# A change to a kernel

A Trainium2 kernel in raw Bass. Each change is traced through the code before it is run; then its result is given, and at the end why.

## The inputs

From the reference program:

~~~python
D_MODEL = 1024
BATCH = 1
SEQ = 128
DEPTH = 2
DEC_BATCH = 1
DEC_SEQ = 512
PAST_LEN = 128
GRID_W = 64
ROPE_THETA = 10000.0
NORM_EPS = 1e-6
Q_BLOCK = 128
NEG_INF = -1e30
DIFF_HEADS = 4
DIFF_QK_DIM = 64
DIFF_V_DIM = 2 * DIFF_QK_DIM
MLA_HEADS = 8
MLA_Q_RANK = 384
MLA_KV_RANK = 256
MLA_NOPE_DIM = 64
MLA_ROPE_DIM = 32
MLA_V_DIM = 64
AB_IN_SIZES = (DIFF_HEADS * 2 * DIFF_QK_DIM, DIFF_HEADS * 2 * DIFF_QK_DIM, DIFF_HEADS * DIFF_V_DIM,
               MLA_Q_RANK, MLA_KV_RANK, MLA_ROPE_DIM)
AB_IN = sum(AB_IN_SIZES)
AB_OUT = DIFF_HEADS * DIFF_V_DIM + MLA_HEADS * MLA_V_DIM
SWA_HEADS = 16
SWA_KV_HEADS = 4
SWA_GROUP = SWA_HEADS // SWA_KV_HEADS
SWA_HEAD_DIM = 64
WINDOW = 128
SWA_OUT = SWA_HEADS * SWA_HEAD_DIM
SWA_IN = SWA_OUT + 2 * SWA_KV_HEADS * SWA_HEAD_DIM
N_EXPERTS = 16
N_GROUPS = 4
EXPERTS_PER_GROUP = N_EXPERTS // N_GROUPS
TOP_K = 2
D_EXPERT = 256
N_AB_LAYERS = (DEPTH + 1) // 2
N_SWA_LAYERS = DEPTH // 2
F32 = jnp.float32
~~~

The reference program's inputs, by name, type and shape:

~~~text
x_prompt: float32 [1, 128, 1024]
x_sample: float32 [1, 512, 1024]
cache_diff_k: float32 [1, 1, 128, 4, 2, 64]
cache_diff_v: float32 [1, 1, 128, 4, 128]
cache_mla_ckv: float32 [1, 1, 128, 256]
cache_mla_krope: float32 [1, 1, 128, 32]
cache_swa_k: float32 [1, 1, 128, 4, 64]
cache_swa_v: float32 [1, 1, 128, 4, 64]
c: float32 [1, 1024]
c_ctx: float32 [1024]
ada_w: float32 [2, 1024, 6144]
ada_b: float32 [2, 6144]
norm1_g: float32 [2, 1024]
norm2_g: float32 [2, 1024]
final_norm_g: float32 [1024]
ab_w_in: float32 [1, 1024, 2208]
diff_lambda: float32 [1, 4, 64]
diff_subln_g: float32 [1, 128]
mla_q_norm_g: float32 [1, 384]
mla_w_qb: float32 [1, 384, 768]
mla_kv_norm_g: float32 [1, 256]
mla_w_kvb: float32 [1, 256, 1024]
ab_w_out: float32 [1, 1024, 1024]
swa_w_in: float32 [1, 1024, 1536]
swa_sink: float32 [1, 16]
swa_w_out: float32 [1, 1024, 1024]
router_w: float32 [1024, 16]
router_bias: float32 [16]
moe_w_gate: float32 [2, 16, 1024, 256]
moe_w_up: float32 [2, 16, 1024, 256]
moe_w_down: float32 [2, 16, 256, 1024]
~~~

## The kernel

This version passes the check below. Parts that the changes do not touch are left out, as marked.

~~~python
import math
from contextlib import ExitStack
import numpy as np
import concourse.bass as bass
from concourse import mybir
F32 = mybir.dt.float32
I32 = mybir.dt.int32
ALU = mybir.AluOpType
ACT = mybir.ActivationFunctionType
AX_X = mybir.AxisListType.X
P = 128
D = 1024
KC = D // P
MT = 5
PROMPT = 4
KT = 6
CACHE_KT, PROMPT_KT = 4, 5
# ... lines 18 to 22 left out
NG, EPG = 4, 4
# ... lines 24 to 28 left out
KB = 256
# ... lines 30 to 60 left out
def attention_units(l):
    heads = [("diff", h) for h in range(8)] + [("mla", h) for h in range(8)] if l == 0 else \
        [("swa", h) for h in range(16)]
    units = []
    for p in range(len(heads) // 2):
        for m in range(MT):
            for kind, h in heads[2 * p:2 * p + 2]:
                if m == PROMPT:
                    kts = [PROMPT_KT]
                elif kind == "swa":
# ... lines 71 to 73 left out
                units.append((kind, m, h, kts))
    return units
def pieces(kts):
    out = []
    for j, t in enumerate(kts):
# ... lines 79 to 83 left out
def build(nc, x_prompt, x_sample, cache_diff_k, cache_diff_v, cache_mla_ckv, cache_mla_krope, cache_swa_k,
# ... lines 85 to 88 left out
    with ExitStack() as ctx:
        def sb(name, shape, dt=F32):
            return ctx.enter_context(nc.sbuf_tensor(name, shape, dt))
        def sem(name):
            return ctx.enter_context(nc.semaphore(name))
        def per_layer(name):
            return [sem(f"{name}_l{l}") for l in range(2)]
        def scratch(name, shape, dt=F32):
            return nc.dram_tensor(name, shape, dt, kind="Internal").ap()
        class Repeated:
            def __init__(self, name, total):
                self.sem, self.total = sem(name), total
            def at(self, l, n):
                return l * self.total + n
        ps = ctx.enter_context(nc.psum_tensor("ps", [P, 8, 512], F32))
        X = sb("x_rows", [P, MT * D])
        H = sb("region_h", [P, 20 * KB])
        A = sb("region_a", [P, 80 * KB])
# ... lines 107 to 110 left out
        def view(region, at, *dims):
            v = region[:, at:at + int(np.prod(dims))]
            names = "abcd"[:len(dims)]
            if len(dims) > 1:
                v = v.rearrange(f"p ({' '.join(names)}) -> p {' '.join(names)}", **dict(zip(names[1:], dims[1:])))
            return v
# ... lines 117 to 123 left out
        w_in = view(A, 0, KC, AB_IN)
        qaT = view(A, KC * AB_IN, 4, MT * P)
        qbT = view(A, 0, MH, MT * P)
        kbT = view(A, 20 * KB, MH, NKEY)
        vb = view(A, 44 * KB, KT, 512)
        w_swa = view(A, 0, KC, SWA_IN)
        w_swao = view(A, 48 * KB, KC, D)
        ada_ring = [[view(R, i * 16 * KB, KC, 512) for i in range(3)] for R in (B, A)]
# ... lines 132 to 146 left out
        rmul = [view(ST, (2 + i) * P, P) for i in range(2)]
        arow = [view(ST, (4 + i) * P, P) for i in range(2)]
        acol = [view(ST, (6 + i) * P, 96) for i in range(2)]
        ada_out = [[view(A, KC * AB_IN + i * 512, 512) for i in range(2)], [view(ST, 8 * KB + i * 512, 512) for i in range(2)]]
        junk = view(ST, 4 * KB, D)
        qrow = view(ST, 0, 512)
        krow = view(ST, 2 * KB, 512)
        rtmp = view(ST, 4 * KB, 512)
        rtmp2 = view(ST, 6 * KB, 512)
        qlrow = view(ST, 8 * KB, QL)
        cvrow = view(ST, 8 * KB + QL, CKV + KR)
        qbrow = [view(ST, 0, 768), view(ST, 8 * KB, 768)]
# ... lines 159 to 164 stand in the diff
        bc = [view(A, at * KB, 4, D) for at in (56, 0)]
        xg = [[view(A, at * KB + i * D, D) for i in range(2)] for at in (72, 16)]
        xgT = [[view(A, at * KB + i * D, KC, P) for i in range(2)] for at in (48, 24)]
        yr = [view(H, i * D, D) for i in range(2)]
        aT = [view(H, 8 * KB + i * 2 * P, 2 * P) for i in range(2)]
        ebuf = [view(H, 10 * KB + i * 2 * P, 2 * P) for i in range(2)]
        slot_lo = view(H, 0, 2 * MT, P)
        hit = view(H, 5 * KB, NT, E)
        slot_ge, slot_hi = view(H, 5 * KB + NT * E, 2 * MT, NT), view(H, 8 * KB, 2 * MT, NT)
        slotf, slotd, slotn = (view(H, 10 * KB + i * 2 * MT, 2 * MT) for i in range(3))
        rt = [12 * KB]
        def route_tmp(*dims):
            at = rt[0]
            rt[0] += int(np.prod(dims))
            assert rt[0] <= 20 * KB
            return view(H, at, *dims)
        sel, prod, o1, o2, mask = (route_tmp(MT, NG, EPG) for _ in range(5))
        pairs = route_tmp(MT * NG, 6)
        gs, goh, ing, ing2, oh1, oh2, eqt = (route_tmp(MT, 4) for _ in range(7))
        mx5 = route_tmp(MT)
        tot, cum, pref, slot = (route_tmp(MT, E) for _ in range(4))
        cnt, ntile, ends, starts = (route_tmp(E) for _ in range(4))
        thr_hit = route_tmp(E, MT)
        le_hit = route_tmp(E, E)
        cache_k = sb("cache_k_rows", [P, 512])
        cache_c = view(ST, 8 * KB + QL + CKV + KR, CKV + KR)
        sqj = sb("square_out", [P, 384])
        ckv_g = sb("ckv_g", [P, CKV])
        ada_cols = [sb(f"ada_cols{l}", [P, 96]) for l in range(2)]
        cin = sb("cond_in", [P, 2, KC])
        cex = sb("cond_exp", [P, 2, KC])
        csil = sb("cond_silu", [P, 2, KC])
        gcols = sb("gain_cols", [P, 4])
        rw = sb("router_w_sb", [P, KC, E])
        rbias = sb("router_bias_sb", [P, E])
        sink8 = sb("sink8", [P, 16])
        lam = sb("lam", [P, 8])
        ss = sb("sum_squares", [P, 16])
        var = sb("variance", [P, 16])
        rstd = sb("rstd", [P, 16])
        mhalf = sb("minus_half", [P, 16])
        nmx = sb("neg_max", [P, 4])
        mxs = sb("row_max", [P, 4])
        rsum = sb("row_sum", [P, 4])
        rrec = sb("row_rec", [P, 4])
        orow = sb("head_rows", [P, 2, P])
        osq = sb("head_squares", [P, P])
        scores = sb("scores", [P, MT, E])
        wsel = sb("wsel", [P, 4, MT])
        slots = sb("slots", [P, 2, MT], I32)
        eidf = sb("eid_f", [P, NT])
        eidi = sb("eid_i", [P, NT], I32)
        idall = sb("slot_ids", [P, NT], I32)
        idt = [sb(f"slot_ids_now{i}", [P, 1], I32) for i in range(2)]
        ada_rows = scratch("ada_rows", [2, 2, 6 * D])
        h2_dram = scratch("h2_rows", [MT * P, D])
        y_dram = scratch("expert_rows", [NT * P, D])
        ld_cst, ld_c, ld_x, ld_x2, ld_small, ld_mod = (sem(n) for n in ("ld_cst", "ld_c", "ld_x", "ld_x2", "ld_small", "ld_mod"))
        ld_ada = [sem(f"ld_ada{i}") for i in range(3)]
        ld_win, ld_lat, ld_cache, ld_vcache = (sem(n) for n in ("ld_win", "ld_lat", "ld_cache", "ld_vcache"))
# ... lines 225 to 240 stand in the diff
        ld_bc = Repeated("ld_bc", 64)
        s_ss = Repeated("s_ss", MT)
        s_var = Repeated("s_var", MT)
        s_rstd = Repeated("s_rstd", MT)
        s_xn = Repeated("s_xn", MT)
        s_n1t = Repeated("s_n1t", MT)
        s_n1a = Repeated("s_n1a", MT)
        s_n1d = Repeated("s_n1d", MT)
# ... lines 249 to 260 stand in the diff
        s_x = Repeated("s_mixT", UNITS // 2)
        s_xe = Repeated("s_mixed", UNITS // 2)
        s_op = Repeated("s_outproj", 2 * MT)
        s_oped = Repeated("s_outevac", 2 * MT)
        s_xup = Repeated("s_xup", MT)
        s_n2ss = Repeated("s_n2ss", MT)
        s_n2var = Repeated("s_n2var", MT)
        s_n2r = Repeated("s_n2r", MT)
        s_h2 = Repeated("s_h2", MT)
        s_n2t = Repeated("s_n2t", MT)
        s_n2a = Repeated("s_n2a", MT)
        s_n2d = Repeated("s_n2d", MT)
# ... lines 273 to 296 left out
        s_mt, s_gu, s_dn, s_xea, s_xed, s_ex, s_mc, s_act, s_yea, s_yed, s_idc, s_comb = (
            per_layer(n) for n in ("s_moeT", "s_gateup", "s_down", "s_xTa", "s_xTd", "s_moeexp", "s_moechain",
                                   "s_moeact", "s_yea", "s_yed", "s_idcopy", "s_combined"))
# ... lines 300 to 311 left out
        scale_of = {"diff": 64 ** -0.5, "mla": MQ ** -0.5, "swa": 64 ** -0.5}
# ... lines 313 to 319 left out
        def q_of(l, u):
            kind, m, h, _ = u
            half = slice((h % 2) * 64, (h % 2) * 64 + 64)
            if kind == "mla":
                return qbT[0:MQ, h, m * P:(m + 1) * P]
            return (qaT if kind == "diff" else qsT)[half, h // 2, m * P:(m + 1) * P]
        def k_of(l, u, kt, n):
            kind, m, h, _ = u
            half = slice((h % 2) * 64, (h % 2) * 64 + 64)
            cols = slice(kt * P, (kt + n) * P)
            if kind == "mla":
                return kbT[0:MQ, h, cols]
            return kaT[half, h // 2, cols] if kind == "diff" else ksT[half, h // 4, cols]
        def v_of(l, u, kt):
            kind, m, h, _ = u
            if kind == "diff":
                return vd[:, kt, (h // 2) * P:(h // 2 + 1) * P]
            return vb[:, kt, h * 64:(h + 1) * 64] if kind == "mla" else vs[:, kt, (h // 4) * 64:(h // 4 + 1) * 64]
        def score_row(u, w):
            return ps[:, 2 * (u % 3):2 * (u % 3) + 2, :].rearrange("p a b -> p (a b)")[:, 0:w]
        def probs_t(u, j):
            return ps[:, 6, j * P:(j + 1) * P] if j < 4 else ps[:, 2 * (u % 3) + 1, P:2 * P]
        def v_width(u):
            return P if u[0] == "diff" else 64
# ... lines 344 to 349 left out
        def _(sp):
            sp.dma_start(cin[:, 0, :], c_s.rearrange("a (p k) -> p (a k)", k=KC)).then_inc(ld_c, 16)
            sp.dma_start(cin[:, 1, :], c_ctx.rearrange("(p k) -> p k", k=KC)).then_inc(ld_c, 16)
            def ada_addends(l):
                for q in range(2):
                    sp.dma_start(radd[l][48 * q:48 * q + 48, :], ada_b[l].rearrange("(j p) -> j p", p=P)).then_inc(ld_mod, 16)
                    for j, n, g in ((0, 1, None), (1, 1, norm1_g), (2, 2, None), (4, 1, norm2_g), (5, 1, None)):
                        at = 48 * q + 8 * j
                        src = consts[0:8 * n, C_ONE:C_ONE + P] if g is None else g[l].rearrange("(j p) -> j p", p=P)
                        sp.dma_start(rmul[l][at:at + 8 * n, :], src).then_inc(ld_mod, 16)
            def ada_weights(l, first, end):
                for i in range(12 * l + first, 12 * l + end):
# ... lines 362 to 384 left out
            def load_rows(dst, l, j, s):
                for q in range(2):
                    sp.dma_start(dst[q], row_bc(ada_rows[l, q:q + 1, j * D:(j + 1) * D])).then_inc(s, 16)
            load_rows(gate, 0, 2, ld_gate.sem)
            sp.wait_ge(s_abrow, MT)
            sp.wait_ge(s_aba, 3 * MT)
            sp.wait_ge(s_abd, 2 * MT)
            sp.dma_start(new_diff_k.rearrange("a b s h t d -> s (a b h t d)"), krow).then_inc(s_about, 16)
            sp.dma_start(new_diff_v.rearrange("a b s h d -> s (a b h d)"), vd[:, PROMPT_KT, :]).then_inc(s_about, 16)
            sp.dma_start(new_mla_ckv.rearrange("a b s d -> s (a b d)"), cvrow[:, 0:CKV]).then_inc(s_about, 16)
            sp.dma_start(new_mla_krope.rearrange("a b s d -> s (a b d)"), cvrow[:, CKV:]).then_inc(s_about, 16)
            sp.wait_ge(s_kvp, 14)
# ... lines 397 to 403 stand in the diff
                if l == 0:
# ... lines 405 to 411 stand in the diff
                    sp.wait_ge(s_comb[0], MT)
                    sp.dma_start(w_swao, swa_w_out[0].rearrange(kp, p=P)).then_inc(ld_wout.sem, 16)
                    for t in range(2):
                        sp.dma_start(cache_k.rearrange("p (h t d) -> p h t d", t=2, d=64)[:, :, t, :],
                                     cache_swa_k.rearrange("a b s h d -> s (a b h) d")).then_inc(ld_scache, 16)
                    sp.dma_start(vs[:, CACHE_KT, :], cache_swa_v.rearrange("a b s h d -> s (a b h d)")).then_inc(ld_scache, 16)
                    sp.wait_ge(s_n1t.sem, s_n1t.at(1, MT))
                    sp.wait_ge(s_adast, 32)
                    load_rows(gate, 1, 2, ld_gate.sem)
                    sp.wait_ge(s_swrow, MT)
                    sp.dma_start(new_swa_k.rearrange("a b s h d -> s (a b h) d"), ksrow[:, :, 0, :]).then_inc(s_swout, 16)
                    sp.dma_start(new_swa_v.rearrange("a b s h d -> s (a b h d)"), vs[:, PROMPT_KT, :]).then_inc(s_swout, 16)
                    sp.wait_ge(s_swp, 3 * MT)
                    for w, j in enumerate((4, 3)):
# ... lines 426 to 482 left out
        def _(act):
            act.wait_ge(ld_c, 32)
            nc.scalar.activation(cex[:], cin[:], ACT.Exp, scale=-1.0).then_inc(s_cexp, 1)
            act.dma_start(sqj[:, 0:256], row_bc(diff_lambda.rearrange("l a d -> l (a d)"))).then_inc(ld_small, 16)
# ... lines 487 to 510 left out
            def ada_rows_out(l, first, end):
                for i in range(12 * l + first, 12 * l + end):
# ... lines 513 to 522 left out
            nc.scalar.activation(lam[:, 2:4], lam[:, 0:2], ACT.Exp).then_inc(s_lamx, 1)
# ... lines 524 to 531 left out
            def ab_transposed(m):
                act.wait_ge(s_abt, 4 * m + 2)
                kt = PROMPT_KT if m == PROMPT else m
                nc.scalar.activation(kaT[:, :, kt * P:(kt + 1) * P], ps[:, 1, :].rearrange("p (c t) -> p c t", c=4),
# ... lines 536 to 541 left out
            for m in range(MT):
# ... lines 543 to 546 left out
                nc.scalar.activation(sqj[:, 0:QL], ps[:, 4 + n % 4, 0:QL], ACT.Square, accum_out=ss[:, 8:9])\
# ... lines 548 to 550 left out
                nc.scalar.activation(sqj[:, 0:CKV], ps[:, 4 + (n + 1) % 4, 0:CKV], ACT.Square, accum_out=ss[:, 9:10])\
# ... lines 552 to 560 left out
                kt = PROMPT_KT if m == PROMPT else m
                nc.scalar.activation(vd[:, kt, :], ps[:, 4 + (n + 4) % 4, :], ACT.Copy).then_inc(s_aba, 1)
# ... lines 563 to 574 left out
                m, half = divmod(j, 2)
                if m >= 2 and half == 0:
                    act.wait_ge(s_qbt, 2 * (m - 1))
                act.wait_ge(s_qbp, j + 1)
                nc.scalar.activation(qbrow[m % 2][:, half * 384:(half + 1) * 384], ps[:, 4 + j % 4, 0:384], ACT.Copy)\
                    .then_inc(s_qba, 1)
                if half and m:
                    qb_transposed(m - 1)
            qb_transposed(MT - 1)
            for kt in range(KT):
                act.wait_ge(s_kvp, 2 * kt + 1)
                nc.scalar.activation(vb[:, kt, :], ps[:, 4 + (2 * kt) % 4, :], ACT.Copy).then_inc(s_kva, 1)
            def attention(l):
# ... lines 588 to 594 stand in the diff
                        act.wait_ge(s_x.sem, s_x.at(l, j + 1))
                        dst = hT[:, chunk, m * P:(m + 1) * P]
                        if kind == "diff":
                            ins = nc.scalar.activation(dst, ps[:, 7, P:2 * P], ACT.Copy, scale=lam[:, 5:6])
# ... lines 599 to 608 stand in the diff
                        kind, m, h, kts = U[i]
# ... lines 610 to 620 stand in the diff
                            .then_inc(s_p.sem, 1)
            def norm2(l):
                for m in range(MT + 3):
                    if m < MT:
                        act.wait_ge(s_xup.sem, s_xup.at(l, m + 1))
                        if m:
                            act.wait_ge(s_n2ss.sem, s_n2ss.at(l, m))
                        nc.scalar.activation(junk, x_rows[:, m, :], ACT.Square, accum_out=ss[:, m:m + 1])\
                            .then_inc(s_n2ss.sem, 1)
                    if 2 <= m <= MT + 1:
                        act.wait_ge(s_n2t.sem, s_n2t.at(l, m - 1))
                        nc.scalar.activation(xgT[l][m % 2][:, 0:4, :],
                                             ps[:, 4, :].rearrange("p (c t) -> p c t", c=4), ACT.Copy)\
# ... lines 634 to 638 left out
            def experts(l):
# ... lines 640 to 657 left out
                gathered(0, 1)
                with act.Fori(0, NP - 1) as i:
                    silu(i, 1)
                    gathered(i + 1, 0)
                    out_rows(i, 0)
                    silu(i + 1, 0)
                    gathered(i + 1, 1)
                    out_rows(i, 1)
                silu(NP - 1, 1)
                gathered(NP, 0)
                out_rows(NP - 1, 0)
                silu(NP, 0)
# ... lines 670 to 677 stand in the diff
            for m in range(MT + 2):
                if m < MT:
                    first_weighted(0, m)
                if 1 <= m <= MT:
                    act.wait_ge(s_comb[0], m)
                    square_sum(1, m - 1)
                if m >= 2:
                    norm1_evac(1, m - 2)
            def sw_transposed(m, kt):
                if kt != CACHE_KT:
                    act.wait_ge(s_swt, 3 * m + 1)
                    nc.scalar.activation(qsT[:, 0:4, m * P:(m + 1) * P], ps[:, 0, :].rearrange("p (c t) -> p c t", c=4),
                                         ACT.Copy).then_inc(s_swta, 1)
                    act.wait_ge(s_swt, 3 * m + 3)
                else:
                    act.wait_ge(s_swt, 3 * MT + 1)
                nc.scalar.activation(ksT[:, :, kt * P:(kt + 1) * P], ps[:, 2, :].rearrange("p (c t) -> p c t", c=4),
                                     ACT.Copy).then_inc(s_swta, 1)
            for m in range(MT):
                sw_transposed(m, PROMPT_KT if m == PROMPT else m)
            sw_transposed(MT, CACHE_KT)
# ... lines 699 to 706 stand in the diff
                if m < MT:
                    first_weighted(1, m)
                if m:
                    act.wait_ge(s_comb[1], m)
                    if m > 1:
                        act.wait_ge(s_fss, m - 1)
                    nc.scalar.activation(junk, x_rows[:, m - 1, :], ACT.Square, accum_out=ss[:, m - 1:m]).then_inc(s_fss, 1)
        @block.gpsimd
        def _(pool):
            nc.gpsimd.memset(mhalf[:], -0.5).then_inc(s_filled, 1)
            pool.wait_ge(s_filled, 1)
            def inverse_root(at, n, ready, value, done):
# ... lines 719 to 767 left out
        def _(dve):
            steps = [0]
            def link(*instructions):
                for ins in instructions:
                    ins.then_inc(chain_d, 1)
                    steps[0] += 1
                dve.wait_ge(chain_d, steps[0])
            tt = nc.vector.tensor_tensor
            ts = nc.vector.tensor_scalar
            dve.wait_ge(s_cexp, 1)
            link(ts(cex[:], cex[:], 1.0, None, ALU.add))
            link(nc.vector.reciprocal(cex[:], cex[:]))
            tt(csil[:], cin[:], cex[:], ALU.mult).then_inc(s_csil, 1)
            dve.wait_ge(ld_small, 9 * 16)
            l4 = sqj[:, 0:256].rearrange("p (a b d) -> p a b d", a=2, b=2)
            link(tt(sqj[:, 256:384].rearrange("p (a d) -> p a d", a=2), l4[:, :, 0, :], l4[:, :, 1, :], ALU.mult))
            nc.vector.tensor_reduce(lam[:, 0:2], sqj[:, 256:384].rearrange("p (a d) -> p a d", a=2), AX_X, ALU.add)\
                .then_inc(s_lamp, 1)
            dve.wait_ge(s_lamx, 1)
            link(tt(lam[:, 4:5], lam[:, 3:4], lam[:, 2:3], ALU.subtract))
            link(ts(lam[:, 4:5], lam[:, 4:5], -LAMBDA_INIT, None, ALU.add))
            link(ts(lam[:, 5:6], gcols[:, 3:4], 1.0 - LAMBDA_INIT, None, ALU.mult))
            link(ts(sink8[:], sink8[:], 8.0, None, ALU.mult))
            def variance(at, n, width, *, out):
                ts(var[:, at:at + n], ss[:, at:at + n], 1.0 / width, EPS, ALU.mult, ALU.add).then_inc(out, 1)
# ... lines 793 to 795 left out
            def ada(l):
# ... lines 797 to 801 left out
                link(nc.vector.scalar_tensor_tensor(out=arow[l][0:96, :], in0=ps[0:96, 2 + l, 0:P],
                                                    scalar=cst[0:96, C_SCL:C_SCL + 1], in1=radd[l][0:96, :],
                                                    op0=ALU.add, op1=ALU.add))
# ... lines 805 to 807 left out
            def normed(l, m):
# ... lines 809 to 811 left out
                ts(xn[l][m % 2], x_rows[:, m, :], rstd[:, m:m + 1], None, ALU.mult).then_inc(s_xn.sem, 1)
            def norm1_evac(l, m):
                dve.wait_ge(s_n1t.sem, s_n1t.at(l, m + 1))
                for k in range(4, KC):
                    ins = ts(hT[:, k, m * P:(m + 1) * P], ps[:, (m % 2) * 2 + 1, (k - 4) * P:(k - 3) * P],
                             acolumn(l, m, 1, k), acolumn(l, m, 0, k), ALU.mult, ALU.add)
# ... lines 818 to 825 left out
            def rope(dst, src, m, dim, heads, done=None):
# ... lines 827 to 835 left out
                return tt(dst, t, t2, ALU.add)
# ... lines 837 to 840 left out
            def latents_transposed(kt, n):
                dve.wait_ge(s_abt, n)
                nc.vector.tensor_copy(ckvT[:, :, kt * P:(kt + 1) * P], ps[:, 3, 0:2 * P].rearrange("p (c t) -> p c t", c=2))
                nc.vector.tensor_copy(krT[0:KR, kt * P:(kt + 1) * P], ps[0:KR, 3, 2 * P:3 * P]).then_inc(s_abtd, 2 if n % 4 == 0 else 1)
            for m in range(MT):
                n = 5 * m
                dve.wait_ge(s_abss, 2 * m + 2)
                ts(var[:, 8:9], ss[:, 8:9], 1.0 / QL, EPS, ALU.mult, ALU.add)
                ts(var[:, 9:10], ss[:, 9:10], 1.0 / CKV, EPS, ALU.mult, ALU.add).then_inc(s_abvar, 1)
# ... lines 850 to 885 left out
                    dve.sem_inc(s_qbr, 1)
                if m:
                    qb_transposed(m - 1)
            qb_transposed(MT - 1)
            for i in range(8):
                n = 2 * i + 1 if i < 6 else 6 + i
                p, piece = divmod(i, 2)
                cols = slice(0, 512) if piece == 0 else slice(512, NKEY)
                w = 512 if piece == 0 else NKEY - 512
                dve.wait_ge(s_kvp, n + 1)
                nc.vector.tensor_copy(kbT[0:64, 2 * p, cols], ps[0:64, 4 + n % 4, 0:w])
                nc.vector.tensor_copy(kbT[0:64, 2 * p + 1, cols], ps[64:128, 4 + n % 4, 0:w]).then_inc(s_kvd, 1)
# ... lines 898 to 938 stand in the diff
                        dve.wait_ge(s_s.sem, s_s.at(l, i + 1))
                        sc = score_row(i, SW)
                        if kind == "swa":
                            todo = []
                            if m != PROMPT:
                                for j, kt in enumerate(kts[:-1]):
                                    if kt != m:
                                        s = sc[:, j * P:(j + 1) * P]
                                        todo.append(tt(s, s, masks[kt - m], ALU.add))
                            todo.append(nc.vector.tensor_copy(sc[:, w:w + 1], sink8[:, h:h + 1]))
                            link(*todo)
                            w += 1
                        link(nc.vector.tensor_reduce(mxs[:, i % 4:i % 4 + 1], sc[:, 0:w], AX_X, ALU.max))
                        ts(nmx[:, i % 4:i % 4 + 1], mxs[:, i % 4:i % 4 + 1], -scale_of[kind], None, ALU.mult)\
                            .then_inc(s_nm.sem, 1)
                    if i >= 5 and i % 2 and U[i - 5][0] == "diff":
                        j = (i - 5) // 2
# ... lines 956 to 967 stand in the diff
                    dve.wait_ge(ld_x2, 32)
                dve.wait_ge(ld_bc.sem, ld_bc.at(l, 64))
                for m in range(MT + 2):
                    if m < MT:
                        for half in range(2):
                            j = 2 * m + half
                            cols = slice(half * 512, half * 512 + 512)
                            dve.wait_ge(s_op.sem, s_op.at(l, j + 1))
                            t = (prow_a, prow_b)[half]
                            tt(t, ps[:, j % 4, :], gate[cond(m)][:, cols], ALU.mult).then_inc(s_oped.sem, 1)
                            dve.wait_ge(s_oped.sem, s_oped.at(l, j + 1))
                            ins = tt(x_rows[:, m, cols], x_rows[:, m, cols], t, ALU.add)
                        ins.then_inc(s_xup.sem, 1)
                    if 1 <= m <= MT:
# ... lines 982 to 991 left out
                        tt(h2, h2, bc[l][:, 2 + cond(u), :], ALU.add).then_inc(s_h2.sem, 1)
# ... lines 993 to 1005 left out
            def route(l):
                sc4 = scores[:].rearrange("p m (g e) -> p m g e", g=NG)
                dve.wait_ge(s_rx.sem, s_rx.at(l, MT))
                link(ts(scores[:], scores[:], 1.0, None, ALU.add))
                link(nc.vector.reciprocal(scores[:], scores[:]))
                link(tt(sel.rearrange("p m g e -> p m (g e)"), scores[:], rbias[:].unsqueeze(1).broadcast_to([P, MT, E]), ALU.add))
                s20 = sel.rearrange("p m g e -> p (m g) e")
                link(tt(pairs[:, :, 0:3], s20[:, :, 0:3], s20[:, :, 1:4], ALU.add),
                     tt(pairs[:, :, 3:5], s20[:, :, 0:2], s20[:, :, 2:4], ALU.add),
                     tt(pairs[:, :, 5:6], s20[:, :, 0:1], s20[:, :, 3:4], ALU.add))
                link(nc.vector.tensor_reduce(gs.rearrange("p m g -> p (m g)"), pairs, AX_X, ALU.max))
                first_of(gs, goh)
                link(tt(prod, sel, goh.unsqueeze(3).broadcast_to([P, MT, NG, EPG]), ALU.mult))
                link(nc.vector.tensor_reduce(ing, prod.rearrange("p m g e -> p m e g"), AX_X, ALU.add))
                first_of(ing, oh1)
                link(nc.vector.scalar_tensor_tensor(out=ing2, in0=oh1, scalar=NEG, in1=ing, op0=ALU.mult, op1=ALU.add))
# ... lines 1022 to 1025 left out
                tt(mask, o1, o2, ALU.add).then_inc(s_mask.sem, 1)
                for w, o in ((0, o1), (1, o2)):
                    link(tt(prod, sc4, o, ALU.mult))
                    link(nc.vector.tensor_reduce(wsel[:, w, :], prod.rearrange("p m g e -> p m (g e)"), AX_X, ALU.add))
                link(tt(wsel[:, 2, :], wsel[:, 0, :], wsel[:, 1, :], ALU.add))
                link(nc.vector.reciprocal(wsel[:, 3, :], wsel[:, 2, :]))
# ... lines 1032 to 1038 left out
                for m in range(1, MT):
                    link(tt(pref[:, m, :], pref[:, m - 1, :], tot[:, m - 1, :], ALU.add))
                link(tt(cnt, pref[:, MT - 1, :], tot[:, MT - 1, :], ALU.add))
                link(tt(cum, cum, pref, ALU.add))
                link(tt(thr_hit, cnt.unsqueeze(2).broadcast_to([P, E, MT]),
                        cst[:, C_THR:C_THR + 80].rearrange("p (e k) -> p e k", e=E), ALU.is_gt))
                link(nc.vector.tensor_reduce(ntile, thr_hit, AX_X, ALU.add))
                link(tt(le_hit, ntile.unsqueeze(1).broadcast_to([P, E, E]),
                        cst[:, C_LE:C_LE + E * E].rearrange("p (e k) -> p e k", e=E), ALU.mult))
                link(nc.vector.tensor_reduce(ends, le_hit, AX_X, ALU.add))
                link(tt(hit, ends.unsqueeze(1).broadcast_to([P, NT, E]),
                        cst[:, C_IOTA:C_IOTA + NT * E].rearrange("p (t e) -> p t e", e=E), ALU.is_le))
                link(nc.vector.tensor_reduce(eidf[:], hit, AX_X, ALU.add))
                link(ts(eidf[:], eidf[:], float(E - 1), None, ALU.min))
                nc.vector.tensor_copy(eidi[:], eidf[:]).then_inc(s_slots.sem, 1)
                link(tt(starts, ends, ntile, ALU.subtract))
                link(ts(starts, starts, float(P), None, ALU.mult))
                link(tt(slot, cum, starts.unsqueeze(1).broadcast_to([P, MT, E]), ALU.add))
                for w, o in ((0, o1), (1, o2)):
                    link(tt(prod.rearrange("p m g e -> p m (g e)"), slot, o.rearrange("p m g e -> p m (g e)"), ALU.mult))
                    link(nc.vector.tensor_reduce(slotf[:, w * MT:(w + 1) * MT], prod.rearrange("p m g e -> p m (g e)"),
                                                 AX_X, ALU.add))
                link(nc.vector.tensor_copy(slots[:].rearrange("p w m -> p (w m)"), slotf),
                     ts(slotd, slotf, 1.0 / P, None, ALU.mult))
                tiles = cst[:, C_IOTA:C_IOTA + NT * E:E].unsqueeze(1).broadcast_to([P, 2 * MT, NT])
                link(tt(slot_ge, slotd.unsqueeze(2).broadcast_to([P, 2 * MT, NT]), tiles, ALU.is_ge))
                link(nc.vector.tensor_reduce(slotn, slot_ge, AX_X, ALU.add),
                     tt(slot_hi[:, :, 0:NT - 1], slot_ge[:, :, 0:NT - 1], slot_ge[:, :, 1:NT], ALU.subtract),
                     nc.vector.tensor_copy(slot_hi[:, :, NT - 1:NT], slot_ge[:, :, NT - 1:NT]))
                link(nc.vector.scalar_tensor_tensor(out=slotn, in0=slotn, scalar=-float(P), in1=slotf, op0=ALU.mult, op1=ALU.add))
# ... lines 1069 to 1075 left out
            def experts(l):
# ... lines 1077 to 1081 left out
                def silu(i, b):
                    t = 2 * i + b
                    dve.wait_ge(s_ex[l], t + 1)
                    ts(ebuf[b], ebuf[b], 1.0, None, ALU.add).then_inc(s_mc[l], 1)
                    dve.wait_ge(s_mc[l], 3 * t + 1)
                    nc.vector.reciprocal(ebuf[b], ebuf[b]).then_inc(s_mc[l], 1)
# ... lines 1088 to 1112 left out
            def combine(l, m):
                a, b = yc[2 * m], yc[2 * m + 1]
                dve.wait_ge(s_ya.sem, s_ya.at(l, m + 1))
                link(nc.vector.scalar_tensor_tensor(out=a, in0=b, scalar=wsel[:, 1, m:m + 1], in1=a,
                                                    op0=ALU.mult, op1=ALU.add))
                link(tt(a, a, gate[cond(m)], ALU.mult))
                tt(x_rows[:, m, :], x_rows[:, m, :], a, ALU.add).then_inc(s_comb[l], 1)
# ... lines 1120 to 1142 left out
            for m in range(MT):
                for o in range(3):
# ... lines 1145 to 1160 left out
                    kt = PROMPT_KT if m == PROMPT else m
# ... lines 1162 to 1166 left out
                    link(nc.vector.tensor_copy(vs[:, kt, :], src[:, 256:512]),
# ... lines 1168 to 1189 left out
        def _(pe):
            mm = nc.tensor.matmul
            pe.wait_ge(s_csil, 1)
            pe.wait_ge(ld_cst, 16)
            def ada(l, first, end):
                for n in range(first, end):
                    i = 12 * l + n
                    if n < 12:
# ... lines 1198 to 1200 left out
                        for k in range(KC):
                            ins = mm(ps[0:2, 4 + i % 2, :], csil[:, :, k], ada_ring[l][i % 3][:, k, :],
# ... lines 1203 to 1241 left out
            def ab_transposes(m, q, k, ql, cv):
# ... lines 1243 to 1245 left out
                for bank, row, n in ((0, q, 4), (1, k, 4), (2, ql, 3)):
                    if row is None:
# ... lines 1248 to 1257 left out
            for m in range(MT):
                for o, grp in enumerate(AB_ORDER):
# ... lines 1260 to 1262 left out
                    for k in range(KC):
                        ins = mm(ps[:, 4 + n % 4, 0:w], hT[:, k, m * P:(m + 1) * P], w_in[:, k, at:at + w],
# ... lines 1265 to 1287 left out
            for m in range(MT + 1):
                if m < MT:
                    for half in range(2):
# ... lines 1291 to 1293 left out
                        for k in range(3):
                            ins = mm(ps[:, 4 + j % 4, 0:384], qlT[:, k, m * P:(m + 1) * P],
# ... lines 1296 to 1300 left out
            for n in range(14):
# ... lines 1302 to 1308 left out
                for k in range(2):
                    if is_v:
                        kt = n // 2
                        ins = mm(ps[:, 4 + n % 4, :], ckvT[:, k, kt * P:(kt + 1) * P], wkvb[:, k, 512:1024],
                                 start=(k == 0), stop=(k == 1))
                    else:
                        p, piece = divmod(n // 2 if n < 12 else n - 6, 2)
                        cols = slice(0, 512) if piece == 0 else slice(512, NKEY)
                        w = 512 if piece == 0 else NKEY - 512
                        ins = mm(ps[:, 4 + n % 4, 0:w], wkvb[:, k, p * P:(p + 1) * P], ckvT[:, k, cols],
                                 start=(k == 0), stop=(k == 1))
                ins.then_inc(s_kvp, 1)
            pe.wait_ge(s_kva, 6)
            pe.wait_ge(s_kvd, 8)
            pe.wait_ge(s_krc, 8)
            pe.wait_ge(s_qbta, MT)
            pe.wait_ge(s_qbtd, MT)
            pe.wait_ge(ld_vcache, 16)
            pe.wait_ge(s_about, 64)
# ... lines 1328 to 1345 stand in the diff
                    if i < n:
# ... lines 1347 to 1377 stand in the diff
                for m in range(MT + 3):
                    if m < MT:
                        for half in range(2):
                            j = 2 * m + half
                            if j >= 4:
                                pe.wait_ge(s_oped.sem, s_oped.at(l, j - 3))
                            for k in range(KC):
                                ins = mm(ps[:, j % 4, :], hT[:, k, m * P:(m + 1) * P],
                                         w_out[:, k, half * 512:(half + 1) * 512], start=(k == 0), stop=(k == KC - 1))
                            ins.then_inc(s_op.sem, 1)
                    if 2 <= m <= MT + 1:
                        u = m - 2
# ... lines 1390 to 1397 left out
                    if m >= 3:
# ... lines 1399 to 1403 left out
                        for k in range(KC):
                            ins = mm(ps[:, 6, 0:E], xgT[l][u % 2][:, k, :], rw[:, k, :], start=(k == 0), stop=(k == KC - 1))
# ... lines 1406 to 1408 left out
                mm(ps[:, 7, 0:80], tri, m80, start=True, stop=True)
                mm(ps[:, 7, 80:160], ones, m80, start=True, stop=True).then_inc(s_cnt.sem, 1)
# ... lines 1411 to 1413 left out
                for j in range(2 * MT):
                    ins = mm(ps[:, 3, 0:NT], slot_lo[:, j, :], slot_hi[:, j, :], start=(j == 0), stop=(j == 2 * MT - 1))
# ... lines 1416 to 1421 left out
            def experts(l):
# ... lines 1423 to 1432 left out
                def gate_up(i, b):
# ... lines 1434 to 1437 left out
                    for q, w in enumerate((wg[b], wg[b], wu[b], wu[b])):
                        for k in range(KC):
                            ins = mm(ps[:, 2 + b, q * P:(q + 1) * P], w[:, k, (q % 2) * P:(q % 2 + 1) * P],
                                     xgT[l][b][:, k, :], start=(k == 0), stop=(k == KC - 1))
                    ins.then_inc(s_gu[l], 1)
                def down(i, b):
# ... lines 1444 to 1448 left out
                    for half in range(2):
                        for q in range(2):
                            ins = mm(ps[:, 4 + 2 * b + half, :], aT[b][:, q * P:(q + 1) * P],
# ... lines 1452 to 1473 left out
            def sw_transposes(m, q, k):
# ... lines 1475 to 1477 left out
                if q is not None:
# ... lines 1479 to 1487 left out
            for m in range(MT):
                for o in range(3):
# ... lines 1490 to 1492 left out
                    for k in range(KC):
                        ins = mm(ps[:, 4 + n % 4, :], hT[:, k, m * P:(m + 1) * P], w_swa[:, k, o * 512:(o + 1) * 512],
# ... lines 1495 to 1515 left out
def kernel(**inputs):
# ... lines 1517 to 1522 left out
    for name in _INS + ['consts']:
        a = constants() if name == 'consts' else _np.ascontiguousarray(inputs[name])
        arrays[f"in_{name}_dram"] = a
        args.append(nc.dram_tensor(f"in_{name}_dram", a.shape, _mybir.dt.from_np(a.dtype), kind="ExternalInput").ap())
    for i, (shape, dtype) in enumerate(_OUTS):
        dt = _mybir.dt.from_np(_np.dtype(dtype))
        args.append(nc.dram_tensor(f"out_{i}_dram", shape, dt, kind="ExternalOutput").ap())
# ... lines 1530 to 1532 left out
~~~

## The check

Each version is built for the chip and then run in the instruction-level simulator with its race detector on. The run must end, and the outputs must be finite and agree with the reference within bounds. A version can fail by a data race, a semaphore race, a deadlock, NaN or inf, wrong values, a read of memory that it has not written, or a refusal by the build. The simulator fills memory that was never written with NaN and refuses most reads of bytes that still belong to an earlier tile. The race detector takes semaphore waits and drains, with what follows from them, as order. Queue order serves between TensorE's matmuls and transposes, except in the row-tile case below; on another engine it does not order a compute instruction's write after an earlier compute instruction's read, whatever the distance. It also counts as data races, when nothing orders them, two engines on one PSUM bank and 32-partition quadrant, reads included; two matmuls from different row tiles of one tiling mode into one bank and quadrant; and two Pool instructions in which different Q7 cores both read or both write the same 16 partitions, the cores being counted from each operand's start partition. A wait on an engine's compute instruction covers its earlier compute instructions. Most reads of SBUF or PSUM bytes last written under another tensor's name are refused, padding included.

## Change 1, to the kernel above

~~~diff
--- before.py
+++ after.py
@@ -159,6 +159,7 @@
         qsrow = view(ST, 0, D)
         ksrow = view(ST, 8 * KB, 4, 2, 64)
         prow = [view(ST, i * SW, SW) for i in range(3)]
+        first_half = view(A, 56 * KB, P)
         pT = [view(ST, 3 * SW + i * SW, MT, P) for i in range(2)]
         gate = [view(G, i * D, D) for i in range(2)]
         xn = [gate, [view(ST, 0, D), view(ST, 8 * KB, D)]]
@@ -225,16 +226,12 @@
         units = [attention_units(l) for l in range(2)]
         UNITS = len(units[0])
         assert UNITS == len(units[1])
-        blocks = [[(u, u + 2, u + 3, u + 5 if u % 2 else None)
-                   for u, (kind, *_) in enumerate(units[l]) if kind != "diff" or u % 2] for l in range(2)]
-        def blocks_of(l, n):
-            return sum(b[0] < n for b in blocks[l])
-        def block_of(l, u):
-            return [b[0] for b in blocks[l]].index(u)
         def wide(l, n):
-            return sum(len(units[l][b[0]][3]) == 5 for b in blocks[l][:n])
-        def due(l, i, what):
-            return [(n, b[0]) for n, b in enumerate(blocks[l]) if b[what] == i]
+            return sum(len(u[3]) == 5 for u in units[l][:n])
+        T_AFTER, V_AFTER, X_AFTER = 2, 3, 5
+        def due(i, after):
+            u = i - after
+            return [u] if 0 <= u < UNITS and (after != X_AFTER or u % 2) else []
         ld_wout = Repeated("ld_wout", 16)
         ld_gate = Repeated("ld_gate", 32)
         ld_gate2 = Repeated("ld_gate2", 32)
@@ -249,12 +246,11 @@
         s_s = Repeated("s_scores", UNITS)
         s_nm = Repeated("s_negmax", UNITS)
         s_p = Repeated("s_probs", UNITS)
-        s_cmb = sem("s_combined")
-        s_t = Repeated("s_probsT", len(blocks[0]))
-        s_ta = Repeated("s_pTa", len(blocks[0]))
-        s_td = Repeated("s_pTd", wide(0, len(blocks[0])))
-        s_o = Repeated("s_pv", len(blocks[0]))
-        s_oe = Repeated("s_oevac", len(blocks[0]))
+        s_t = Repeated("s_probsT", UNITS)
+        s_ta = Repeated("s_pTa", UNITS)
+        s_td = Repeated("s_pTd", wide(0, UNITS))
+        s_o = Repeated("s_pv", UNITS)
+        s_oe = Repeated("s_oevac", UNITS)
         s_or = Repeated("s_orow", UNITS // 2)
         s_ovar = Repeated("s_ovar", 4 * MT)
         s_orstd = Repeated("s_orstd", 4 * MT)
@@ -397,7 +393,7 @@
             sp.wait_ge(s_krc, 8)
             sp.dma_start(w_abo, ab_w_out[0].rearrange(kp, p=P)).then_inc(ld_wout.sem, 16)
             sp.wait_ge(s_about, 64)
-            sp.wait_ge(s_o.sem, s_o.at(0, 4 * MT))
+            sp.wait_ge(s_o.sem, s_o.at(0, 8 * MT))
             sp.dma_start(x_rows[:, 0:4, :], x_sample.rearrange("a (m p) d -> p (a m) d", p=P)).then_inc(ld_x2, 16)
             sp.dma_start(x_rows[:, 4, :], x_prompt.rearrange("a p d -> p (a d)")).then_inc(ld_x2, 16)
             for l in range(2):
@@ -405,7 +401,7 @@
                     for w, j in enumerate((4, 3)):
                         load_rows([bc[0][:, 2 * w, :], bc[0][:, 2 * w + 1, :]], 0, j, ld_bc.sem)
                     sp.wait_ge(s_s.sem, s_s.at(0, len(units[0])))
-                    sp.wait_ge(s_o.sem, s_o.at(0, len(blocks[0])))
+                    sp.wait_ge(s_o.sem, s_o.at(0, UNITS))
                     ada_weights(1, 0, 3)
                     ada_addends(1)
                 else:
@@ -588,7 +584,7 @@
                 U = units[l]
                 n = len(U)
                 for i in range(n + 5):
-                    for _, u in due(l, i, 3):
+                    for u in due(i, X_AFTER):
                         j = u // 2
                         kind, m, h, _ = U[2 * j]
                         chunk = h // 2 + (4 if kind == "mla" else 0)
@@ -599,10 +595,10 @@
                         else:
                             ins = nc.scalar.activation(dst, ps[:, 7, P:2 * P], ACT.Copy)
                         ins.then_inc(s_xe.sem, 1)
-                    for b, u in due(l, i, 1):
+                    for u in due(i, T_AFTER):
                         w = min(len(U[u][3]), 4)
-                        act.wait_ge(s_t.sem, s_t.at(l, b + 1))
-                        nc.scalar.activation(pT[b % 2][:, 0:w, :],
+                        act.wait_ge(s_t.sem, s_t.at(l, u + 1))
+                        nc.scalar.activation(pT[u % 2][:, 0:w, :],
                                              ps[:, 6, 0:w * P].rearrange("p (c t) -> p c t", c=w), ACT.Copy)\
                             .then_inc(s_ta.sem, 1)
                     if i < n:
@@ -610,11 +606,7 @@
                         w = len(kts) * P + (kind == "swa")
                         act.wait_ge(s_nm.sem, s_nm.at(l, i + 1))
                         if i >= 3:
-                            u = i - 3
-                            if U[u][0] == "diff" and u % 2 == 0:
-                                act.wait_ge(s_cmb, u // 2 + 1)
-                            else:
-                                act.wait_ge(s_t.sem, s_t.at(l, block_of(l, u) + 1))
+                            act.wait_ge(s_t.sem, s_t.at(l, i - 2))
                         sc = score_row(i, w)
                         nc.scalar.activation(prow[i % 3][:, 0:w], sc, ACT.Exp, bias=nmx[:, i % 4:i % 4 + 1],
                                              scale=scale_of[kind], accum_out=rsum[:, i % 4:i % 4 + 1])\
@@ -670,8 +662,8 @@
                 out_rows(NP - 1, 1)
                 out_rows(NP, 0)
             attention(0)
-            act.wait_ge(s_t.sem, s_t.at(0, len(blocks[0])))
-            act.wait_ge(s_o.sem, s_o.at(0, len(blocks[0])))
+            act.wait_ge(s_t.sem, s_t.at(0, UNITS))
+            act.wait_ge(s_o.sem, s_o.at(0, UNITS))
             norm2(0)
             ada_rows_out(1, 0, 12)
             experts(0)
@@ -699,8 +691,8 @@
             act.wait_ge(s_swout, 32)
             act.wait_ge(s_swt, 3 * MT + 1)
             attention(1)
-            act.wait_ge(s_t.sem, s_t.at(1, len(blocks[1])))
-            act.wait_ge(s_o.sem, s_o.at(1, len(blocks[1])))
+            act.wait_ge(s_t.sem, s_t.at(1, UNITS))
+            act.wait_ge(s_o.sem, s_o.at(1, UNITS))
             norm2(1)
             experts(1)
             for m in range(MT + 1):
@@ -898,41 +890,35 @@
             def attention(l):
                 U = units[l]
                 n = len(U)
-                def rows_out(b, u):
+                def rows_out(u):
                     kind, m, h, _ = U[u]
                     j = u // 2
                     col = slice(u % 4, u % 4 + 1)
-                    dve.wait_ge(s_o.sem, s_o.at(l, b + 1))
-                    if j >= 2 and (kind == "diff" or u % 2 == 0):
+                    dve.wait_ge(s_o.sem, s_o.at(l, u + 1))
+                    if j >= 2 and u % 2 == 0:
                         dve.wait_ge(s_x.sem, s_x.at(l, j - 1))
-                    if kind == "diff":
-                        ts(orow[:, j % 2, :], ps[:, 7, 0:P], rrec[:, (u - 1) % 4:(u - 1) % 4 + 1], None, ALU.mult)\
-                            .then_inc(s_oe.sem, 1)
-                        dve.wait_ge(s_oe.sem, s_oe.at(l, b + 1))
+                    link(nc.vector.reciprocal(rrec[:, col], rsum[:, col]))
+                    if kind == "diff" and u % 2 == 0:
+                        ts(first_half, ps[:, 7, 0:P], rrec[:, col], None, ALU.mult).then_inc(s_oe.sem, 1)
+                    elif kind == "diff":
+                        link(ts(rrec[:, col], rrec[:, col], lam[:, 4:5], None, ALU.mult))
+                        dve.wait_ge(s_oe.sem, s_oe.at(l, u))
+                        nc.vector.scalar_tensor_tensor(out=orow[:, j % 2, :], in0=ps[:, 7, 0:P], scalar=rrec[:, col],
+                                                       in1=first_half, op0=ALU.mult, op1=ALU.add).then_inc(s_oe.sem, 1)
+                        dve.wait_ge(s_oe.sem, s_oe.at(l, u + 1))
                         link(nc.vector.tensor_tensor_reduce(out=osq[:], in0=orow[:, j % 2, :], in1=orow[:, j % 2, :],
                                                             scale=1.0, scalar=0.0, op0=ALU.mult, op1=ALU.add,
                                                             accum_out=ss[:, 12 + j % 2:13 + j % 2]))
                         variance(12 + j % 2, 1, P, out=s_ovar.sem)
                     else:
-                        link(nc.vector.reciprocal(rrec[:, col], rsum[:, col]))
                         half = slice((u % 2) * 64, (u % 2) * 64 + 64)
                         ts(orow[:, j % 2, half], ps[:, 7, 0:64], rrec[:, col], None, ALU.mult).then_inc(s_oe.sem, 1)
                         if u % 2:
-                            dve.wait_ge(s_oe.sem, s_oe.at(l, b + 1))
+                            dve.wait_ge(s_oe.sem, s_oe.at(l, u + 1))
                             if l or j:
                                 dve.wait_ge(s_or.sem, s_or.at(l, j))
                             dve.sem_inc(s_or.sem, 1)
                 for i in range(n + 3):
-                    if 0 < i < n and i % 2 == 0 and U[i - 1][0] == "diff":
-                        w = len(U[i - 1][3]) * P
-                        first, second = (slice(u % 4, u % 4 + 1) for u in (i - 2, i - 1))
-                        dve.wait_ge(s_p.sem, s_p.at(l, i))
-                        link(nc.vector.reciprocal(rrec[:, first], rsum[:, first]),
-                             nc.vector.reciprocal(rrec[:, second], rsum[:, second]))
-                        link(nc.vector.scalar_tensor_tensor(out=rrec[:, second], in0=rsum[:, first], scalar=lam[:, 4:5],
-                                                            in1=rrec[:, second], op0=ALU.mult, op1=ALU.mult))
-                        nc.vector.scalar_tensor_tensor(out=prow[(i - 1) % 3][:, 0:w], in0=prow[(i - 1) % 3][:, 0:w],
-                                                       scalar=rrec[:, second], in1=prow[(i - 2) % 3][:, 0:w], op0=ALU.mult, op1=ALU.add).then_inc(s_cmb, 1)
                     if i < n:
                         kind, m, h, kts = U[i]
                         w = len(kts) * P
@@ -956,12 +942,12 @@
                         dve.wait_ge(s_orstd.sem, s_orstd.at(l, j + 1))
                         ts(orow[:, j % 2, :], orow[:, j % 2, :], rstd[:, 12 + j % 2:13 + j % 2], None, ALU.mult)\
                             .then_inc(s_or.sem, 1)
-                    for b, u in due(l, i, 1):
+                    for u in due(i, T_AFTER):
                         if len(U[u][3]) == 5:
-                            dve.wait_ge(s_t.sem, s_t.at(l, b + 1))
-                            nc.vector.tensor_copy(pT[b % 2][:, 4, :], probs_t(u, 4)).then_inc(s_td.sem, 1)
-                    for b, u in due(l, i, 2):
-                        rows_out(b, u)
+                            dve.wait_ge(s_t.sem, s_t.at(l, u + 1))
+                            nc.vector.tensor_copy(pT[u % 2][:, 4, :], probs_t(u, 4)).then_inc(s_td.sem, 1)
+                    for u in due(i, V_AFTER):
+                        rows_out(u)
             def out_and_norm2(l):
                 dve.wait_ge(ld_gate.sem, ld_gate.at(l, 32))
                 if l == 0:
@@ -1328,18 +1314,18 @@
             def attention(l):
                 U = units[l]
                 n = len(U)
-                def times_values(b, u):
-                    pe.wait_ge(s_ta.sem, s_ta.at(l, b + 1))
-                    if wide(l, b + 1):
-                        pe.wait_ge(s_td.sem, s_td.at(l, wide(l, b + 1)))
-                    if b:
-                        pe.wait_ge(s_oe.sem, s_oe.at(l, b))
-                    pairs = sum(x[3] is not None and x[3] <= u + 3 for x in blocks[l])
-                    if pairs:
+                def times_values(u):
+                    pe.wait_ge(s_ta.sem, s_ta.at(l, u + 1))
+                    if wide(l, u + 1):
+                        pe.wait_ge(s_td.sem, s_td.at(l, wide(l, u + 1)))
+                    if u:
+                        pe.wait_ge(s_oe.sem, s_oe.at(l, u))
+                    pairs = (u + V_AFTER - X_AFTER + 1) // 2
+                    if pairs > 0:
                         pe.wait_ge(s_xe.sem, s_xe.at(l, pairs))
                     kts = U[u][3]
                     for j, kt in enumerate(kts):
-                        ins = mm(ps[:, 7, 0:v_width(U[u])], pT[b % 2][:, j, :], v_of(l, U[u], kt),
+                        ins = mm(ps[:, 7, 0:v_width(U[u])], pT[u % 2][:, j, :], v_of(l, U[u], kt),
                                  start=(j == 0), stop=(j == len(kts) - 1))
                     ins.then_inc(s_o.sem, 1)
                 for i in range(n + 5):
@@ -1347,31 +1333,28 @@
                         u = U[i]
                         if i >= 3:
                             pe.wait_ge(s_p.sem, s_p.at(l, i - 2))
-                            if wide(l, blocks_of(l, i - 2)):
-                                pe.wait_ge(s_td.sem, s_td.at(l, wide(l, blocks_of(l, i - 2))))
+                            if wide(l, i - 2):
+                                pe.wait_ge(s_td.sem, s_td.at(l, wide(l, i - 2)))
                         for col, kt, w in pieces(u[3]):
                             ins = mm(score_row(i, SW)[:, col:col + w * P], q_of(l, u),
                                      k_of(l, u, kt, w), start=True, stop=True)
                         ins.then_inc(s_s.sem, 1)
-                    for _, u in due(l, i, 3):
+                    for u in due(i, X_AFTER):
                         j = u // 2
                         pe.wait_ge(s_or.sem, s_or.at(l, j + 1))
-                        pe.wait_ge(s_oe.sem, s_oe.at(l, sum(x[2] < i for x in blocks[l])))
+                        pe.wait_ge(s_oe.sem, s_oe.at(l, min(i - V_AFTER, UNITS)))
                         if j:
                             pe.wait_ge(s_xe.sem, s_xe.at(l, j))
                         nc.tensor.transpose(ps[:, 7, P:2 * P], orow[:, j % 2, :], ident).then_inc(s_x.sem, 1)
-                    for b, u in due(l, i, 1):
-                        if U[u][0] == "diff":
-                            pe.wait_ge(s_cmb, u // 2 + 1)
-                        else:
-                            pe.wait_ge(s_p.sem, s_p.at(l, u + 1))
-                        if b:
-                            pe.wait_ge(s_ta.sem, s_ta.at(l, b))
+                    for u in due(i, T_AFTER):
+                        pe.wait_ge(s_p.sem, s_p.at(l, u + 1))
+                        if u:
+                            pe.wait_ge(s_ta.sem, s_ta.at(l, u))
                         for j in range(len(U[u][3])):
                             ins = nc.tensor.transpose(probs_t(u, j), prow[u % 3][:, j * P:(j + 1) * P], ident)
                         ins.then_inc(s_t.sem, 1)
-                    for b, u in due(l, i, 2):
-                        times_values(b, u)
+                    for u in due(i, V_AFTER):
+                        times_values(u)
             def out_and_router(l, w_out):
                 pe.wait_ge(s_xe.sem, s_xe.at(l, len(units[l]) // 2))
                 pe.wait_ge(ld_wout.sem, ld_wout.at(l, 16))
~~~

### Trace

1. Hunks, in order.
- `first_half = view(A, 56 * KB, P)`: a new [128,128] view in region A.
- `blocks`, `blocks_of` and `block_of` go; `wide` counts units; `due(i, after)` uses offsets 2, 3 and 5.
- `s_cmb` is removed; `s_t`, `s_ta`, `s_o`, `s_oe` now total UNITS, and `s_td` totals `wide(0, UNITS)`.
- SP: `s_o` target goes from 4*MT to 8*MT before `x_rows`, and to UNITS before `ada_weights(1, 0, 3)`.
- ACT: `due`, `pT[u % 2]`, and the `prow` reuse wait `s_t.at(l, i - 2)`; end waits use UNITS.
- DVE: the combination of probabilities is removed; `rows_out(u)` scales each diff half out of bank 7 and joins them through `first_half`. The `pT` copy is per unit.
- PE: `times_values(u)`, the scores, the output transpose and the probability transposes are counted per unit.

2. Units. Layer 0 has 16 heads, 8 pairs x 5 m x 2 = 80 units. Units 0..39 are diff, 40..79 mla. `due` gives T(u) at trip u+2, V(u) at u+3, and X of an odd u at u+5.

3. Is the arithmetic the same? `lam[:, 4:5]` is exp(second) - exp(first) - LAMBDA_INIT, so negative lambda. An even unit gives PV/rsum. An odd unit multiplies the reciprocal by negative lambda, then `in0*scalar + in1` adds `first_half`. That is PV1/r1 - lambda*PV2/r2, the wanted difference, and it is then normalised with true scale. Values agree.

4. Is `prow[i%3]` safe to overwrite? At i=3 ACT waits `s_t` 1, so unit 0's transposes are done. At i=41 it waits 39, unit 38. PE issues T(i-3) in trip i-1, ahead of scores(i), so the wait is also reachable.

5. Score banks: unit i reuses 2*(i%3) and the next bank from unit i-3. PE waits `s_p` i-2 (exp of unit i-3 finished) and `s_td` at wide(i-2), which counts units 0..i-3, including that unit's fifth-chunk copy. The `s_p` wait also covers unit i-3's score writes, which for diff come from the other row tile; queue order covers the transposes. No gap at i=3 (wide(1)) or i=79 (wide(77)).

6. `pT[u%2]`: ACT rewrites it after `s_t` u+1. T(u) sits in PE trip u+2 while V(u-2) sits in trip u+1, so the wait on T(u) covers V(u-2). DVE's fifth chunk waits on the same count. Bank 6 reuse waits `s_ta` u, ACT's copy of unit u-1.

7. Bank 7. V(u) waits `s_oe` u, meaning the rows of unit u-1 were read. It also waits for X copies: (u-1)//2. For u=3 that is 1, and X(1) was issued in trip 6, the same trip but before V(3). For u=10 it is 4 (odd units 1,3,5,7; X(7) in trip 12). X at trip i waits `s_oe` min(i-3, 80): trip 6 wants 3, units 0..2, all V's issued so far. So DVE reads, ACT reads and PE writes of bank 7 alternate. At the last X, i=84, the target is 80, which `rows_out(79)` supplies in DVE trip 82.

8. `rsum`: DVE reads unit u's column in trip u+3. ACT writes that column again for unit u+4 after `s_nm` u+5, which DVE issues in trip u+4, after `link` has waited on the reciprocal. The RAW side runs `s_p` to T(u) to `s_ta` to `s_o`. `rrec` is rewritten four units later, when `s_o` u+5 implies `s_oe` u+4. Both hold.

9. `orow[:, j%2]`: `s_x` j-1 is waited at u=2j, before both halves; for diff the write comes at 2j+1, later on the same queue with that wait already passed. X of pair j-2 is issued in trip 2j+2, and DVE needs it in 2j+3, so there is no cycle. For diff, the `s_or` increment in trip 2j+6 (i odd: i=2j+6 would be even, see next step).

10. Correction: `j = (i - 5) // 2` with i odd was written for the earlier pairing. The condition prints `if i >= 5 and i % 2 and U[i - 5][0] == "diff"`, so i=5 normalises pair 0, whose variance came in `rows_out(1)` at trip 4. PE takes X(1) in trip 6, after `s_or` 1. Trip 43 has j=19 with U[38] diff, the last one. All 20 pairs are served and the order is consistent, with no deadlock.

11. `first_half` against itself: written for even u with `s_oe` increment to u+1; the odd unit waits `s_oe.at(l, u)`, which is exactly that write. The odd read increments `s_oe` and is waited on by `s_oe.at(l, u + 1)` before the next even write. It is an SBUF operand with `ps` the only PSUM tensor input, and same start partition: legal.

12. `first_half` against other tenants of region A. With KB=256 floats it spans A floats 14336..14463. `vb` is 44 KB plus 6*512 floats (12 KB), ending at 56 KB: disjoint. `qaT` starts at KC*2208 = 17664 floats, 69 KB: disjoint. `ada_ring[1]` spans 0..48 KB. `bc[0] = view(A, 56 KB, 4, D)` spans floats 14336..18431, so `bc[0][:, 0, 0:128]` is precisely `first_half`.

13. Who writes `bc[0]` and when? SP: `sp.wait_ge(s_o.sem, s_o.at(0, 8 * MT))`, i.e. `s_o` 40; two `x_rows` loads; then in l=0 `load_rows([bc[0][:, 2 * w, :], ...], 0, j, ld_bc.sem)` with w=0. No wait stands between; all these lines are visible. So the DMA into `bc[0][:, 0, :]` is ordered only behind V(39).

14. Does V(39) order the last read of `first_half`? V(39) waits `s_oe` 39, which covers unit 38's write. The read is in `rows_out(39)`, DVE trip 42, itself behind `dve.wait_ge(s_o.sem, s_o.at(l, 40))`. Both SP's DMA and DVE's read thus depend on `s_o` 40 and neither depends on the other. SP never waits on `s_oe` 40 there. The x loads do not help, since they too are issued behind `s_o` 40 only and so are not ordered behind that read. Earlier the diff join lived in `prow`, so nothing in A at 56 KB was live past that point.

15. Remaining places: SP's later wait UNITS before the `ada_ring` loads of `vb`'s bytes covers every V. `x_rows` loads behind `s_o` 40 follow all diff PV and scores, as before. The layer 1 path has no diff unit, so `first_half` is unused there.

16. Weighing: indices, counts and values of the per-unit pipeline are consistent. One fault stands: the `bc[0]` row load overwrites `first_half` with no order against unit 39's `scalar_tensor_tensor` read. It exists on every schedule as a missing order, whether or not the bytes arrive early enough to change a value. The expected first failure is a data race between the SP-issued DMA and VectorE in region A.

Verdict before the run: it fails with a data race (chance of passing: 4 in 100).

### Result

The version failed with a data race.

~~~text
RaceCondition: Single-core race (core 0)
WRITE(region_a) without proper synchronization with prior op READ(region_a) which is DVE instruction #457, but this WRITE is only synchronized with DVE instructions through #451. The current op is SDMA packets on HWDGE queue of SP (qSPDynamicHW) engines 0,1,2,3,4,5,6,7,8,9,10,11,12,13,14,15 (#45 on engine 0).
Prior Instruction I-3219 : DVE TensorScalarPtr wait:S[s_oevac]>=39 out=[dt.float32@head_rows_set+128:[[256, 128], [1, 128]]] in=[dt.float32@ps_set+3584:[[4096, 128], [1, 128]], dt.float32@row_rec_set+3:[[4, 128], [1, 1]], dt.float32@region_a_set+14336:[[20480, 128], [1, 128]]] op0=AluOpType.mult reverse0=False op1=AluOpType.add reverse1=False apply_transpose=False is_tensor_scalar_addr=False is_scalar_tensor_tensor=True is_tensor_tensor_scan=False negate_second_output=False  update:S[s_oevac]++1
Current Instruction I-117 :  SP DMACopy out=[dt.float32@region_a_set+14336:[[20480, 128], [1, 1024]]] in=[dt.float32@ada_rows_set+4096:[[0, 128], [1, 1024]]] queue=qSPDynamicHW mode=Copy oob_is_err=True cce_op=AluOpType.bypass single_packet=False ant_dge_precooked=True  update:S[ld_bc]+=16
~~~

## Trying a fix

Steps 12 to 14 found it: SP DMACopy I-117 writes `region_a` from 14336, which is `bc[0][:, 0, :]`, while DVE #457 (I-3219, `wait:S[s_oevac]>=39`) reads `first_half` there. SP is ordered only through DVE #451; it needs that read's own increment, `s_oe` 40.

~~~diff
--- before.py
+++ after.py
@@ -399,4 +399,5 @@
             for l in range(2):
                 if l == 0:
+                    sp.wait_ge(s_oe.sem, s_oe.at(0, 8 * MT))
                     for w, j in enumerate((4, 3)):
                         load_rows([bc[0][:, 2 * w, :], bc[0][:, 2 * w + 1, :]], 0, j, ld_bc.sem)
~~~

Unit 39's `scalar_tensor_tensor` raises `s_oe` to 40, so the wait puts its read, and the earlier uses of `first_half`, before all four `bc[0]` loads. Unit 40's increment follows `s_o` 41, and V(40) waits for `s_oe` 40, so the count has no semaphore race. DVE needs `ld_bc` only after attention, so no cycle appears. The remaining risk is a later fault that the early stop hid; the recounted bank 7, `pT` and `rrec` orders hold. Chance of passing: 93 in 100.

The patched version passed the check.

The run confirms that the added wait closes the reported race and that the per-unit counts stand; the patched version was not run on a chip. The patch cures the fault and keeps the whole change. It gives up the overlap of all four `bc[0]` loads with unit 39's join, though only the load of `bc[0][:, 0, :]` touches `first_half`. The `x_rows` loads stand ahead of the new wait and still follow `s_o` 40, not `s_oe` 40; this cause does not touch them.

## Why change 1 failed

The deciding rule is from the code: a wait on `s_o` covers the product, not the DVE read after it. Before the change the diff join worked in `prow`, and `rows_out` read no view in region A, so the old wait was enough for these loads.

On a chip the order is equally missing. The Trainium skill's page on DMA gives the completion semaphore as the ordering, and no semaphore holds this DMA back until the read. Damage is possible but depends on timing; not run on a chip.

The trace in hindsight. The forecast was right. Steps 12 to 14 decided it. Step 9 is false in "the `s_or` increment in trip 2j+6": `j = (i - 5) // 2` with odd i gives trip 2j+5, as step 10 then works out with trips 5 and 43. The patched version passes with the per-unit counts unchanged, so the simulator accepts the pipeline that steps 3 to 11 describe, apart from the trip misnamed in step 9. Step 15's remark on the `x_rows` loads leans on that view's definition, which is left out.

To carry over. When a change adds a scratch view into a shared region, list each access to those bytes through another view, by a DMA or by an engine. Check that each such write is ordered against the new view's reads and writes, and each such read against its writes. An order behind the matmul that feeds a read is not an order behind the read.
